# A change to a kernel

A Trainium2 kernel in raw Bass. Each change is traced through the code before it is run; then its result is given, and at the end why.

## The inputs

From the reference program:

~~~python
D_MODEL = 1024
BATCH = 1
SEQ = 256
DEPTH = 2
DEC_BATCH = 8
DEC_SEQ = 4
PAST_LEN = 256
PAGE_SIZE = 128
HEAD_DIM = 64
N_HEADS_A = D_MODEL // HEAD_DIM
MOBA_BLOCK = 256
MOBA_TOPK = 3
MOBA_QCHUNK = 128
DIL_GROUPS = ((128, 1), (512, 4), (2048, 16))
N_GROUPS_B = len(DIL_GROUPS)
N_HEADS_B = D_MODEL // (2 * HEAD_DIM)
W_MAX = max(w for w, _ in DIL_GROUPS)
ROT_DIM = HEAD_DIM // 4
ROPE_THETA = 500000.0
ATTN_SCALE = HEAD_DIM ** -0.5
D_FF = 2816
N_EXPERTS = 8
TOP_K = 2
D_FF_EXPERT = 3584
MOE_BLOCK = 128
N_A_LAYERS = DEPTH // 2
N_B_LAYERS = DEPTH - N_A_LAYERS
N_DENSE = (DEPTH + 1) // 2
N_MOE = DEPTH // 2
RMS_EPS = 1e-6
kernel_name = 'yoco_moba_dilated_moe_step'
~~~

The reference program's inputs, by name, type and shape:

~~~text
x_prompt: float32 [1, 256, 1024]
x_sample: float32 [8, 4, 1024]
cache_a_k: float32 [1, 20, 128, 16, 64]
cache_a_v: float32 [1, 20, 128, 16, 64]
cache_b_k: float32 [8, 256, 8, 64]
cache_b_v: float32 [8, 256, 8, 64]
page_table: int32 [8, 2]
norm_attn_a: float32 [1, 1024]
w_qkv_a: float32 [1, 1024, 3072]
qnorm_a: float32 [1, 64]
knorm_a: float32 [1, 64]
w_o_a: float32 [1, 1024, 1024]
norm_kv_b: float32 [1024]
w_kv_b: float32 [1024, 1024]
knorm_b: float32 [64]
norm_attn_b: float32 [1, 1024]
w_q_b: float32 [1, 1024, 1536]
qnorm_b: float32 [1, 64]
w_o_b: float32 [1, 512, 1024]
norm_ffn: float32 [2, 1024]
w_gu_dense: float32 [1, 1024, 5632]
w_down_dense: float32 [1, 2816, 1024]
w_router: float32 [1, 1024, 8]
w_gu_moe: float32 [1, 8, 1024, 7168]
w_down_moe: float32 [1, 8, 3584, 1024]
~~~

## The kernel

This version passes the check below. Parts that the changes do not touch are left out, as marked.

~~~python
import concourse.bass as bass
from concourse import mybir
from contextlib import ExitStack
F32 = mybir.dt.float32
F32R = mybir.dt.float32r
I32 = mybir.dt.int32
ALU = mybir.AluOpType
ACT = mybir.ActivationFunctionType
AXX = mybir.AxisListType.X
AXXY = mybir.AxisListType.XY
P = 128
D = 1024
KD = D // P
SEQ = 256
NSEQ, QLEN = 8, 4
# ... lines 16 to 18 left out
PAGE = 128
NPHYS = 20
DH = 64
HA, HB, GB = 16, 8, 3
FF = 2816
KF = FF // P
NE = 8
FE = 3584
KE = FE // P
SCALE = DH ** -0.5
EPS = 1e-6
NEG = -1e30
TB = [(0, P), (P, P), (2 * P, NSAMP)]
PIECE = 2048
RAW = 6
RING = 12
SPL = 3
QKV_P, WO_P, GU_P, DN_P, KV_P, QB_P, WOB_P = 12, 4, 22, 16, 4, 6, 2
PRE = QKV_P + WO_P + GU_P + DN_P + KV_P + QB_P + WOB_P
CAP, NG = 96, 3
HALF_W = (512, 384)
EXP_GU = 32
DN_CHUNKS = [2] * 12 + [1] * 4
EXP_DN = len(DN_CHUNKS)
PER = EXP_GU + EXP_DN
# ... lines 44 to 49 stand in the diff
                  ("ones", P), ("slots", P), ("expert", NE * 3), ("over", 2 * NE * 2), ("row0", 3 * NE), ("extra", NE), ("fold", NE),
                  ("g_attn_a", KD), ("g_ffn0", KD), ("g_kv", KD), ("g_attn_b", KD), ("g_ffn1", KD),
                  ("qn_a", 1), ("kn_a", 1), ("qn_b", 1), ("kn_b", 1), ("eps", 1)):
    CONST[_name] = (_at, _at + _n)
    _at += _n
NCONST = _at
MASK_A = 384 + 2 * NSAMP
REGION = 98176
MASK_B = GB * 384 + 2 * GB * T
NBLK = NE + OVER
P_, S_ = "p", "s"
PARTNER = [*range(8, 16), *range(0, 8), *range(16, 32)]
UNITS_A = [(P_, 0), (S_, 0), (P_, 1), (S_, 1), (P_, 2), (S_, 2), (P_, 3), (P_, 4), (P_, 5), (S_, 3), (P_, 6), (P_, 7)]
UNITS_B = [(P_, 0), (S_, 0), (P_, 1), (S_, 1), (P_, 2), (P_, 3)]
def unit_jobs(units):
    jobs, of = [], []
    for kind, i in units:
        of.append(list(range(len(jobs), len(jobs) + (2 if kind == P_ else 1))))
        jobs += [(kind, 2 * i), (kind, 2 * i + 1)] if kind == P_ else [(kind, i)]
    return jobs, of
def build_program(nc, io):
    ctx = ExitStack()
    with ctx:
        def sb(name, shape, dt=F32):
            return ctx.enter_context(nc.sbuf_tensor(name, shape, dt))
        named = {}
        def sem(name):
            if name not in named:
                named[name] = ctx.enter_context(nc.semaphore(name))
            return named[name]
# ... lines 80 to 83 left out
        wexp = nc.alloc_sbuf_tensor_at("wexp", [P, RING, PIECE], F32, offset=nc.sbuf_base - 4 * RING * PIECE)
# ... lines 85 to 94 left out
        def con(name, rows=P):
            a, b = CONST[name]
            return cst[0:rows, a:b]
# ... lines 98 to 154 left out
        def score_unit(b, k, g):
            t = next(i for i, js in enumerate(b["of"]) if k in js)
            first, n = b["of"][t][0], len(b["of"][t])
            return b["ng"] * first + n * g + k - first
# ... lines 159 to 192 left out
        xgs = at("xgs", 89088, [P, D])
        out_toks = at("out_toks", 73728, [P, D])
        rw = sb("rw", [P, KD, NE])
# ... lines 196 to 209 left out
        h_rows = nc.dram_tensor("h_rows", (NBLK + 1, CAP, D), F32, kind="Internal").ap()
        o_rows = nc.dram_tensor("o_rows", (NBLK + 1, CAP, D), F32, kind="Internal").ap()
        h_flat, o_flat = (x.rearrange("b s d -> (b s) d") for x in (h_rows, o_rows))
        def whole(rows, i):
            return rows[i].rearrange("s d -> (s d)").rearrange("(p n) -> p n", p=P)
        def block_rows(rows, n):
            return rows[bass.ds(n, 1)].rearrange("b s d -> (b s) d")
        T_E, T_H, T_N = 0, OVER + 1, 2 * OVER + 2
        pgt = sb("pgt", [1, 2 * NSEQ], I32)
# ... lines 219 to 224 left out
        W += [cols(io["w_qkv_a"][0], 256 * i, 256) for i in range(QKV_P)]
        W += [cols(io["w_o_a"][0], 256 * i, 256) for i in range(WO_P)]
        for i in range(GU_P // 2):
            W += [cols(io["w_gu_dense"][0], o + 256 * i, 256) for o in (0, FF)]
        for i in range(DN_P):
            W += [cols(io["w_down_dense"][0][1408 * (i % 2):1408 * (i % 2 + 1), :], P * (i // 2), P)]
        W += [cols(io["w_kv_b"], 256 * i, 256) for i in range(2)]
        W += [cols(io["w_q_b"][0], 256 * i, 256) for i in range(QB_P)]
        W += [cols(io["w_kv_b"], 512 + 256 * i, 256) for i in range(2)]
        W += [cols(io["w_o_b"][0], 512 * i, 512) for i in range(WOB_P)]
        assert len(W) == PRE and PRE % RAW == 0 and PRE % SPL == 0 and PER % RING == 0 and RING == RAW + 2 * SPL
        raw_loaded = [sem(f"raw_loaded{i}") for i in range(RAW)]
        exp_loaded = raw_loaded + [sem(f"exp_loaded{i}") for i in range(RAW, RING)]
# ... lines 238 to 294 left out
        def key_load(eng, b, n):
# ... lines 296 to 303 left out
            if b is A:
                for j in range(2):
                    pg = eng.value_load(pgt[0:1, 2 * seq + j:2 * seq + j + 1], min_val=0, max_val=NPHYS - 1)
                    eng.dma_start(b["keys"][slot][:, :, P * j:P * j + P],
                                  io["cache_a_k"][bass.ds(pg, 1), lo:lo + 512, :].rearrange("a (c p) n -> p (a c) n", p=P)).then_inc(loaded, 16)
            else:
                eng.dma_start(b["keys"][slot][:, :, 0:PAST], io["cache_b_k"][seq].rearrange("(c p) n -> p c n", p=P)).then_inc(loaded, 32)
# ... lines 311 to 316 left out
            ins.then_inc(sem(f"new_keys_{tg}"), 1)
        def query_block(eng, copy, b, gr):
            tg, nj, ng, groups = b["tag"], b["nj"], b["ng"], b["nj"] // 4
            if gr == 0:
                eng.wait_ge(sem(f"qblk_{tg}"), 1)
                eng.wait_ge(sem(f"finished_{tg}"), b["nrot"])
            else:
                eng.wait_ge(sem(f"scored_{tg}"), sample_scored(b, groups - 1))
            for g in range(ng):
                for r in range(2):
                    n, step = 4 * b["qrow"], b["qrow"] + 8
                    blk = b["qblk"][64 * r:64 * r + 64, g * n:g * n + n + 32].rearrange("p (s x) -> p s x", x=step)[:, :, 0:b["qrow"]]
                    ins = copy(blk.rearrange("p s (j c) -> p s j c", c=32)[:, :, :, QLEN * r:QLEN * r + QLEN],
                                        b["qT"][64 * r:64 * r + 64, g * nj:(g + 1) * nj, SEQ + 16 * gr:SEQ + 16 * gr + 16]
                                        .rearrange("p j (s q) -> p s j q", q=QLEN))
            ins.then_inc(sem(f"qblk_{tg}"), 1)
        @block.sync
        def _(eng):
            eng.dma_start(cst[:, G0:NCONST], io["const"][:, G0:NCONST]).then_inc(sem("gains_loaded"), 16)
            eng.dma_start(xT[:, :, :], io["xT"]).then_inc(sem("x_loaded"), 16)
            eng.dma_start(cst[:, F0:F0 + P], io["const"][:, F0:F0 + P]).then_inc(sem("sum_loaded"), 16)
            for p in range(2):
                load_piece(eng, p, W[p])
            for lo, hi in ((0, F0), (F0 + P, G0)):
                eng.dma_start(cst[:, lo:hi], io["const"][:, lo:hi]).then_inc(sem("const_loaded"), 16)
# ... lines 342 to 348 stand in the diff
                load_piece(eng, p, W[p])
            for n in range(2, 5):
                key_load(eng, A, n)
            eng.wait_ge(sem("normed_a"), A["nv"])
            for n in range(5, 2 * A["nj"]):
                key_load(eng, A, n)
            eng.wait_ge(sem("scored_a"), sample_scored(A, A["nj"] // 2 - 1))
            for p in range(P_WO + 2, P_WO + WO_P):
                load_piece(eng, p, W[p])
            eng.wait_ge(sem("spv_done_a"), 2 * A["nj"])
            for p in range(P_WO + WO_P, PRE):
                load_piece(eng, p, W[p])
                if p == P_DN:
                    eng.wait_ge(sem("zeros_ready"), 1)
                    eng.dma_start(whole(o_rows, NBLK), zeros[:, :, :].rearrange("p r d -> p (r d)")).then_inc(sem("out_stored"), 16)
            def expert_piece(e, q):
                lo, hi = P * EXP_AT[q], P * EXP_AT[q + 1]
                return io["w_moe"][bass.ds(e, 1), lo:hi].rearrange("e (p n) -> p e n", p=P)
            def expert_load(n, q, e):
                slot, size = q % RING, EXP_SIZE[q % PER]
                eng.dma_start(wexp[:, slot:slot + 1, 0:size], expert_piece(e, q % PER)).then_inc(exp_loaded[slot], 16)
            for q in range(2):
                eng.wait_ge(pieces_split, PRE - RAW + q + 1)
                expert_load(0, q, 0)
            for n in range(4):
                key_load(eng, B, n)
            eng.wait_ge(sem("normed_b"), B["nv"])
            for n in range(4, 2 * B["nj"]):
                key_load(eng, B, n)
            eng.wait_ge(sem("scored_b"), sample_scored(B, 0))
            eng.wait_ge(sem("spv_done_b"), 2 * B["nj"])
            for q in range(2, RING):
                if q < RAW:
                    eng.wait_ge(pieces_split, PRE - RAW + q + 1)
# ... lines 383 to 404 stand in the diff
            with eng.If(over == 0):
                expert_loads(NE - 1, NE - 1, None, None, last=True)
            with eng.Else():
                with eng.Fori(0, OVER) as t:
                    e = entry(bass.ds(t + T_E, 1), NE - 1)
                    e_next = entry(bass.ds(t + T_E + 1, 1), NE - 1)
                    h_next = entry(bass.ds(t + T_H + 1, 1), NBLK - 1)
                    expert_loads(t + NE - 1, e, e_next, h_next)
                expert_loads(OVER + NE - 1, NE - 1, None, None, last=True)
            for i in range(6):
                c, half = i // 2, i % 2
                t0, w = TB[c]
                eng.wait_ge(sem("y_added"), i + 1)
                eng.dma_start(io["y"][t0:t0 + w, 512 * half:512 * half + 512], xtok[0:w, c, 512 * half:512 * half + 512])\
                    .then_inc(sem("y_stored"), 16)
# ... lines 420 to 430 stand in the diff
            def sine(b, r):
                eng.wait_ge(sem(f"shuffled_{b['tag']}"), r + 1)
                nc.gpsimd.tensor_tensor(sq[:, 5 + r % 3], sq[:, 5 + r % 3], con("sin"), ALU.mult).then_inc(sem(f"waved_{b['tag']}"), 1)
            def store_keys(b, out):
                k0 = 8 if b is A else 0
                for half in range(2):
                    lo, hi = b["nj"] // 2 * half, b["nj"] // 2 * (half + 1)
                    eng.wait_ge(sem(f"finished_{b['tag']}"), k0 + hi)
                    eng.dma_start(out[P * lo:P * hi, :].rearrange("(j p) t -> p j t", p=P), b["kT"][:, lo:hi, :])\
                        .then_inc(sem(f"k_stored_{b['tag']}"), 16)
            def clear_queries(b):
                nc.gpsimd.memset(b["qblk"][:, :], 0.0).then_inc(sem(f"qblk_{b['tag']}"), 1)
            def store_values(b, out):
                eng.wait_ge(sem(f"vtok_done_{b['tag']}"), b["nj"])
                eng.dma_start(out[0:SEQ, :].rearrange("(b p) n -> p b n", p=P), b["vtok"][:, 0:2, :]).then_inc(sem(f"v_stored_{b['tag']}"), 16)
                eng.dma_start(out[SEQ:T, :], b["vtok"][0:NSAMP, 2, :]).then_inc(sem(f"v_stored_{b['tag']}"), 16)
            def value_load(b, n):
                tg, slot = b["tag"], n % b["vring"]
                z, groups = n // 4, b["nj"] // 4
                seq, lo = 4 * (z // groups) + n % 4, 512 * (z % groups)
                loaded = sem(f"vraw_loaded{z}")
                if n >= b["vring"]:
                    eng.wait_ge(sem(f"spv_done_{tg}"), n - b["vring"] + 1)
                elif b["vraw_after"][slot] is not None:
                    eng.wait_ge(pieces_split, last_piece(b, b["vraw_after"][slot]) + 1)
                if b is A:
                    for j in range(2):
                        pg = eng.value_load(pgt[0:1, 2 * seq + j:2 * seq + j + 1], min_val=0, max_val=NPHYS - 1)
                        eng.dma_start(b["vraw"][slot][:, j, :], io["cache_a_v"][0][bass.ds(pg, 1), :, lo:lo + 512]
                                      .rearrange("a p n -> p (a n)")).then_inc(loaded, 16)
                else:
                    eng.dma_start(b["vraw"][slot], io["cache_b_v"][seq].rearrange("(j p) n -> p j n", p=P)).then_inc(loaded, 32)
            eng.wait_ge(sem("const_loaded"), 32)
            for r in range(A["nrot"]):
                cosine(A, r)
                sine(A, r)
                if 8 <= r < 12:
                    value_load(A, r - 8)
            for n in range(4, A["vring"]):
                value_load(A, n)
            store_keys(A, io["ak"])
            eng.wait_ge(sem("vtok_turned_a"), 4)
            clear_queries(A)
            for n in range(A["vring"], 2 * A["nj"]):
                value_load(A, n)
            store_values(A, io["av"])
            def norm_add(tag, before):
                for k in range(1, KD):
                    if k == 1:
                        eng.wait_ge(sem("norm_squared"), norm_count(tag, 0) - KD // 2)
                    else:
# ... lines 482 to 488 stand in the diff
            for i in range(NBLK + 1):
                eng.dma_start(whole(h_rows, i), zeros[:, :, :].rearrange("p r d -> p (r d)")).then_inc(sem("cleared"), 16)
            for i in range(NE, NBLK):
                eng.dma_start(whole(o_rows, i), zeros[:, :, :].rearrange("p r d -> p (r d)")).then_inc(sem("cleared"), 16)
            norm_add("norm_b", KD - 1)
            eng.wait_ge(sem("added_dn"), KD)
            eng.wait_ge(sem("out_stored"), 16)
            eng.wait_ge(sem("cleared"), 16 * (NBLK + 1 + OVER))
            eng.dma_start(B["mask"][:, :], io["mask_b"]).then_inc(sem("mask_loaded_b"), 16)
            for r in range(B["nrot"]):
                cosine(B, r)
                sine(B, r)
                if r == 12:
                    store_keys(B, io["bk"])
            eng.wait_ge(sem("gained_b"), B["nrot"])
            clear_queries(B)
            for n in (3, 4, 0, 1, 2):
                value_load(B, n)
            query_block(eng, nc.gpsimd.tensor_copy, B, 0)
            eng.wait_ge(sem("qblk_b"), 2)
            eng.wait_ge(pieces_split, B["pieces"] + (B["nrot"] + B["nv"]) // 2 + 2)
            new_keys(eng, nc.gpsimd.tensor_copy, B, 0)
            eng.wait_ge(sem("new_keys_b"), 1)
            def add_groups(k):
# ... lines 513 to 520 left out
            z1 = B["jobs"].index((S_, 1))
            z0 = B["jobs"].index((S_, 0))
            for k in range(len(B["jobs"])):
                if k == z0:
                    new_keys(eng, nc.gpsimd.tensor_copy, B, 1)
                    eng.wait_ge(sem("new_keys_b"), 2)
                    query_block(eng, nc.gpsimd.tensor_copy, B, 1)
                    eng.wait_ge(sem("qblk_b"), 3)
                add_groups(k)
                if k == z1 + 1:
                    for n in range(B["vring"], 2 * B["nj"]):
                        value_load(B, n)
            store_values(B, io["bv"])
            for k in range(1, KD):
                if k == 1:
                    eng.wait_ge(sem("row_squared"), 1)
                else:
                    eng.wait_ge(sem("row_added"), k - 1)
                eng.wait_ge(sem("row_squared"), k + 1)
                nc.gpsimd.tensor_tensor(sq[:, 0], sq[:, 0], sq[:, k], ALU.add).then_inc(sem("row_added"), 1)
            eng.wait_ge(sem("rows_ready"), 6)
            eng.wait_ge(sem("route_ready"), 2)
            for c in range(3):
                w = TB[c][1]
                for i in range(2):
# ... lines 546 to 551 stand in the diff
                    nc.gpsimd.indirect_dma_start(mixed[i][0:w, c, :], None, o_flat,
                                                 bass.IndirectOffsetOnAxis(ap=rowi[0:w, 2 + i, c:c + 1], axis=0)).then_inc(sem("rows_moved"), 16)
            for b in "ab":
                eng.wait_ge(sem(f"k_stored_{b}"), 32)
                eng.wait_ge(sem(f"v_stored_{b}"), 32)
        @block.tensor
        def _(eng):
            eng.wait_ge(sem("sum_loaded"), 16)
            def take(p):
                eng.wait_ge(pieces_split, p + 1)
            def norm_sum(tag, k):
                if k < KD // 2:
                    eng.wait_ge(sem("norm_squared"), k + 1)
                else:
                    eng.wait_ge(sem("x_squared"), k - KD // 2 + 1)
                ins = nc.tensor.matmul(ps[7][:, 0:T], con("featsum"), sq[:, k], start=k == 0, stop=k == KD - 1)
                if k == KD - 1:
                    ins.then_inc(sem("norm_summed"), 1)
            def norm_total(tag, added):
                eng.wait_ge(sem("norm_added"), added)
                nc.tensor.matmul(ps[NORM_BANK[tag]][:, 0:T], con("featsum"), sq[:, 0], start=True, stop=True).then_inc(sem("norm_summed"), 1)
            def first_tile():
                eng.wait_ge(hi_ready, 1)
                for k in range(KD):
                    eng.wait_ge(sem("norm_lo_ready"), norm_count("norm_a", k))
# ... lines 577 to 777 left out
            def residual(p0, tiles, tag, b, early=False):
                kn, xh, xl, tg = b["nj"], b["ohi"], b["olo"], b["tag"]
                per, groups = tiles[1], kn // 4
                first = 4 * (groups - 1)
                for m in range(2) if early else range(KD):
# ... lines 783 to 789 left out
                    for k in range(first) if early else range(first if m < 2 else 0, kn):
# ... lines 791 to 919 left out
            def take_expert(n, q):
                before = PRE // RAW if q % RING < RAW else 0
                eng.wait_ge(exp_loaded[q % RING], 16 * (PER // RING) * n + 16 * (before + q // RING + 1))
            def gate_or_up(n, q):
# ... lines 924 to 926 left out
                for r in range(NG):
                    for j in range(4):
                        ins = nc.tensor.matmul(ps[NG * part + r][32 * j:32 * j + 32, 0:wd], xg[:, r, 32 * k:32 * k + 32],
                                               wexp[:, q % RING, wd * j:wd * j + wd], start=k == 0, stop=k == KD - 1)
                ins.then_inc(pieces_used, 1)
            def expert_begin(n):
                eng.wait_ge(sem("xg_ready"), n + 1)
                for q in range(8):
                    gate_or_up(n, q)
            def expert(n, last=False):
                for q in range(8, EXP_GU):
                    if q == 8:
                        eng.wait_ge(sem("x_rows"), 6)
                    if q == 16:
                        eng.wait_ge(sem("silu_done"), 6 * n + NG)
                    if q == 24:
                        eng.wait_ge(sem("gated_up"), 6 * n + NG)
                    gate_or_up(n, q)
                    if last and q == 8:
                        eng.wait_ge(sem("out_copied"), n + 1)
                        one_hot_turn(0)
                        one_hot_turn(1)
                    if last and q == 11:
                        one_hot_turn(2)
                kk = 0
                for dq in range(EXP_DN):
                    q = EXP_GU + dq
                    take_expert(n, q)
                    if dq == 0:
                        eng.wait_ge(sem("act_ready"), 6 * n + NG)
                        eng.wait_ge(sem("out_copied"), n + 1)
                        if last:
                            eng.wait_ge(sem("pmt_copied"), NG)
                    for k in range(DN_CHUNKS[dq]):
                        if kk == 16:
                            eng.wait_ge(sem("act_ready"), 6 * n + 2 * NG)
                        for r in range(NG):
                            for j in range(4):
                                ins = nc.tensor.matmul(ps[6 + r // 2][32 * j:32 * j + 32, 256 * (r % 2):256 * (r % 2) + 256], act[:, r, 32 * kk:32 * kk + 32],
                                                       wexp[:, q % RING, k * D + 256 * j:k * D + 256 * j + 256],
                                                       start=kk == 0 and r != 1, stop=kk == KE - 1, skip_group_check=r < 2)
                        kk += 1
                    ins.then_inc(pieces_used, 1)
# ... lines 970 to 974 left out
            for n in range(NE - 1):
                expert(n)
# ... lines 977 to 979 left out
            with eng.If(over == 0):
                expert(NE - 1, last=True)
                scatter()
            with eng.Else():
                with eng.Fori(0, OVER) as t:
                    expert(t + NE - 1)
                    expert_begin(t + NE)
                expert(OVER + NE - 1, last=True)
                scatter()
        @block.scalar
        def _(eng):
# ... lines 991 to 1178 left out
            split_upto(PRE - 1)
            for k in range(KD):
                eng.wait_ge(sem("added_wob"), k + 1)
                nc.scalar.activation(sq[:, k], xT[:, k], ACT.Square).then_inc(sem("row_squared"), 1)
                if k == 4:
                    nc.scalar.activation(qs[:, 0:1], eps, ACT.Sqrt)
            eng.wait_ge(sem("routed"), 1)
            nc.scalar.activation(lg, ps[6][:, 0:T], ACT.Copy).then_inc(sem("logits_copied"), 1)
            eng.wait_ge(sem("mst_ready"), 1)
            eng.wait_ge(sem("rows_summed"), 1)
            nc.scalar.activation(mst[:, 0:2, 1], ps[5][:, 0:2], ACT.Sqrt, bias=eps, scale=1.0 / D)
            nc.scalar.activation(mst[0:NSAMP, 2, 1:2], ps[5][0:NSAMP, 2:3], ACT.Sqrt, bias=con("eps", NSAMP), scale=1.0 / D).then_inc(sem("column_ready"), 1)
            eng.wait_ge(sem("row_factor"), 1)
            for i in range(6):
                half, c = i % 2, i // 2
                w = TB[c][1]
                eng.wait_ge(sem("gained_turned"), i + 1)
                nc.scalar.activation(htok[0:w, c, 512 * half:512 * half + 512], ps[HN_BANK[i]][0:w, :], ACT.Copy, scale=mst[0:w, c, 2:3])\
                    .then_inc(sem("rows_ready"), 1)
            def copy_raw(i):
                half, c = i % 2, i // 2
                w = TB[c][1]
                eng.wait_ge(sem("x_turned"), i + 1)
                nc.scalar.activation(xtok[0:w, c, 512 * half:512 * half + 512], ps[X_BANK[i]][0:w, :], ACT.Copy).then_inc(sem("x_rows"), 1)
            def out_copy(i, tag):
# ... lines 1204 to 1210 stand in the diff
                    if half == 1:
                        eng.wait_ge(sem("gated_up"), 6 * n + r + 1)
# ... lines 1213 to 1219 stand in the diff
                        ins = nc.scalar.activation(out_toks[32 * r:32 * r + 32, 256 * j:256 * j + 256],
                                                   ps[6 + r // 2][row, 256 * (r % 2):256 * (r % 2) + 256], ACT.Copy)
                ins.then_inc(sem("out_copied"), 1)
                for r in range(NG):
                    silu(0, r)
                if last:
                    for r in range(NG):
                        eng.wait_ge(sem("one_hot_turned"), r + 1)
                        nc.scalar.activation(pmt4[:, r, :], ps[(6, 7, 6)[r]][:, 0:T], ACT.Copy).then_inc(sem("pmt_copied"), 1)
                for r in range(NG):
                    silu(1, r)
            for i in range(6):
                copy_raw(i)
# ... lines 1233 to 1239 stand in the diff
                expert(last, last=True)
                eng.wait_ge(pieces_used, PER * last + PER + PRE)
                eng.wait_ge(sem("last_stored"), 16)
                for i in range(2):
                    out_copy(i, "last_copied")
            with eng.If(over == 0):
                finish(NE - 1)
            with eng.Else():
                with eng.Fori(0, OVER) as t:
                    expert(t + NE - 1)
                finish(OVER + NE - 1)
        @block.vector
        def _(eng):
            eng.wait_ge(sem("gains_loaded"), 16)
            done = [0]
            def split_upto(p):
                while done[0] <= min(p, PRE - 1):
                    src = W[done[0]]
                    split_lo(eng, done[0], src.shape[1] * src.shape[2])
                    done[0] += 1
            steps = [0]
            def chain(ins):
                steps[0] += 1
                ins.then_inc(sem("vector_step"), 1)
                eng.wait_ge(sem("vector_step"), steps[0])
# ... lines 1265 to 1457 left out
                    for s in range(2):
                        t = 2 * i + s
                        eng.wait_ge(tile_sem(tiles_gu, 4 * i + 2 + s), tile_count(tiles_gu, 4 * i + 2 + s))
                        if t >= 4:
                            eng.wait_ge(sem("act_lo"), t - 3)
                        V.tensor_tensor(gate_u[:, t % 4], ps[4 * ((i + 1) % 2) + 2 + s][:, 0:T], rs[:, 0], ALU.mult).then_inc(sem("up_normed"), 1)
                        eng.wait_ge(sem("silued"), t + 1)
                        eng.wait_ge(sem("up_normed"), t + 1)
                        V.tensor_tensor(gate_u[:, t % 4], gate_s[:, t % 4], gate_u[:, t % 4], ALU.mult).then_inc(sem("gated"), 1)
                if i >= 1:
                    for s in range(2):
                        t = 2 * (i - 1) + s
                        eng.wait_ge(sem("act_hi"), t + 1)
                        V.tensor_tensor(gl[:, t], gate_u[:, t % 4], gh[:, t].bitcast(F32), ALU.subtract).then_inc(sem("act_lo"), 1)
            for m in range(KD):
                split_upto(P_DN + 2 * m + 3)
                eng.wait_ge(pieces_used, P_DN + 2 * m + 2)
                add_tile(m, "dn")
                norm_gain("norm_b", "g_kv", m)
                norm_lo("norm_b", m, hh, hl)
            eng.wait_ge(sem("norm_lo_ready"), norm_count("norm_b", KD - 1))
            for k in range(KD):
                norm_gain("norm_b2", "g_attn_b", k)
            for k in range(KD):
                norm_lo("norm_b2", k, hh2, hl2)
# ... lines 1483 to 1489 stand in the diff
            V.memset(pslot[:, :, :], 0.0)
            V.memset(ovf[:, 1, :], 1.0)
            V.memset(tabf[:, :], NE - 1.0)
            V.memset(sel[:, :, :], 0.0)
            chain(V.memset(mst[:, :, :], 1.0))
            V.memset(mst[:, :, 0], 0.0).then_inc(sem("mst_ready"), 1)
            for m in range(KD):
                eng.wait_ge(tile_sem(tiles_wob, m), tile_count(tiles_wob, m))
                add_tile(m, "wob")
                V.tensor_scalar(hn[:, m], xT[:, m], cst[:, g1 + m:g1 + m + 1], None, ALU.mult).then_inc(sem("x_gained"), 1)
            def s3(i, rows=P):
                return sel[0:rows, i, :].rearrange("p (c e) -> p c e", e=NE)
            def bc(col):
                return mst[:, :, col:col + 1].to_broadcast([P, 3, NE])
            iota = con("expert").rearrange("p (c e) -> p c e", e=NE)
            def first_max(src, top, onehot):
                chain(V.tensor_reduce(mst[:, :, top], s3(src), AXX, ALU.max))
                chain(V.tensor_tensor(s3(2), s3(src), bc(top), ALU.is_ge))
                chain(V.scalar_tensor_tensor(out=s3(3), in0=s3(2), scalar=-64.0, in1=iota, op0=ALU.mult, op1=ALU.add))
                chain(V.tensor_reduce(mst[:, :, 7], s3(3), AXX, ALU.min))
                chain(V.tensor_tensor(s3(onehot), s3(3), bc(7), ALU.is_equal))
            eng.wait_ge(sem("logits_turned"), 1)
            V.tensor_copy(sel[:, 1, 0:16], ps[7][:, 0:16])
            chain(V.tensor_copy(sel[0:NSAMP, 1, 16:24], ps[7][0:NSAMP, 16:24]))
            first_max(1, 5, 4)
# ... lines 1515 to 1564 left out
            V.transpose(xg[:, 2, :], ps[FIRST_BANKS[1]][:, 0:256]).then_inc(sem("xg_ready"), 1)
# ... lines 1566 to 1572 left out
            V.scalar_tensor_tensor(out=ovf[:, 3, 0:NE], in0=starts, scalar=float(CAP), in1=con("extra"), op0=ALU.mult, op1=ALU.add)
            V.tensor_tensor(s3(10), pslot[:, :, :], con("row0").rearrange("p (c e) -> p c e", e=NE), ALU.add)
            chain(V.tensor_scalar(s3(8), pslot[:, :, :], CAP + 0.5, None, ALU.is_gt))
            chain(V.tensor_tensor(s3(8), s3(8), ovf[:, 3, 0:NE].unsqueeze(1).to_broadcast([P, 3, NE]), ALU.mult))
            chain(V.tensor_tensor(s3(10), s3(10), s3(8), ALU.add))
            V.tensor_tensor(s3(8), s3(4), s3(10), ALU.mult)
            chain(V.tensor_tensor(s3(9), s3(5), s3(10), ALU.mult))
            V.tensor_reduce(rowf[:, 0, :], s3(8), AXX, ALU.add)
            chain(V.tensor_reduce(rowf[:, 1, :], s3(9), AXX, ALU.add))
            chain(V.tensor_scalar(rowf[:, 2:4, :], rowf[:, 0:2, :], float(CAP), None, ALU.add))
            V.tensor_copy(rowi.rearrange("p k c -> p (k c)"), rowf.rearrange("p k c -> p (k c)")).then_inc(sem("route_ready"), 1)
            chain(V.tensor_reduce(tabf[:, T_N:T_N + 1], ov(0), AXX, ALU.max))
            V.tensor_scalar(tabf[:, T_N:T_N + 1], tabf[:, T_N:T_N + 1], float(OVER), None, ALU.mult)
            chain(V.tensor_tensor(fours(0), four(ov(2)), cst[:, j0:j0 + OVER].unsqueeze(2).to_broadcast([P, OVER, 16]), ALU.is_equal))
            chain(V.tensor_tensor(fours(0), fours(0), four(ov(0)), ALU.mult))
            chain(V.tensor_reduce(ovf[:, 4, 0:OVER], fours(0), AXX, ALU.add))
            chain(V.tensor_tensor(fours(80), fours(0), four(ov_e), ALU.mult))
            chain(V.tensor_reduce(ovf[:, 5, 0:OVER], fours(80), AXX, ALU.add))
            V.tensor_scalar(tabf[:, T_E:T_E + OVER], ovf[:, 5, 0:OVER], NE - 1.0, None, ALU.add)
            V.memset(tabf[:, T_H + OVER:T_H + OVER + 1], NBLK - 1.0)
            chain(V.scalar_tensor_tensor(out=ovf[:, 6, 0:OVER], in0=cst[:, j0:j0 + OVER], scalar=-(OVER + 1.0), in1=ovf[:, 4, 0:OVER],
                                         op0=ALU.add, op1=ALU.mult))
            chain(V.tensor_scalar(tabf[:, T_H:T_H + OVER], ovf[:, 6, 0:OVER], NBLK - 1.0, None, ALU.add))
            V.tensor_copy(tab[:, :], tabf[:, :]).then_inc(sem("route_ready"), 1)
            eng.wait_ge(sem("column_ready"), 2)
            chain(V.tensor_scalar(mst[:, :, 5], mst[:, :, 4], 1.0, None, ALU.add))
            chain(V.reciprocal(mst[:, :, 6], mst[:, :, 5]))
            chain(V.tensor_tensor(mst[:, :, 7], mst[:, :, 6], mst[:, :, 4], ALU.mult))
# ... lines 1601 to 1607 stand in the diff
                    V.transpose(act[:, r, 32 * k0:32 * k0 + wd], am[:, r, 0:wd]).then_inc(sem("act_ready"), 1)
                def gate_up(half, r):
                    wd = HALF_W[half]
                    eng.wait_ge(sem("silu_done"), 6 * n + NG * half + r + 1)
                    eng.wait_ge(pieces_used, PER * n + PRE + 16 * half + 16)
                    if half == 1 or not first:
                        eng.wait_ge(sem("act_ready"), 6 * n + NG * half)
                    V.tensor_tensor(am[:, r, 0:wd], sg[:, r, 0:wd], ps[NG + r][:, 0:wd], ALU.mult).then_inc(sem("gated_up"), 1)
                if last:
                    one_hot_last()
                for half in range(2):
                    if half == 1 and last:
                        eng.wait_ge(sem("rows_moved"), 192)
                        eng.wait_ge(sem("x_rows"), 6)
                        eng.wait_ge(sem("route_ready"), 4)
                        for i in range(6):
                            add_mixed(i // 3, i % 3)
                    for r in range(NG):
                        gate_up(half, r)
                    for r in range(NG):
# ... lines 1628 to 1640 stand in the diff
            with eng.If(over == 0):
                expert(NE - 1, last=True)
                for i in range(6):
                    add_rows(i)
            with eng.Else():
                steps[0] = before_last
                with eng.Fori(0, OVER) as t:
                    expert(t + NE - 1)
                expert(OVER + NE - 1, last=True)
                for i in range(6):
                    add_rows(i)
def constants():
    import numpy as np
    c = np.zeros((P, NCONST), np.float32)
    def put(name, a):
        lo, hi = CONST[name]
        c[:, lo:hi] = a
    i = np.arange(P)
    put("ident", np.eye(P))
    side = i // DH
    put("headsum", (side[:, None] == np.arange(32)[None, :]) / DH)
    put("headspread", i[:, None] % 32 == side[None, :])
    put("featsum", np.full((P, P), 1.0 / D))
    half = DH // 8
    cos, sin = np.ones((P, T), np.float32), np.zeros((P, T), np.float32)
# ... lines 1666 to 1678 left out
    put("expert", np.tile(np.arange(NE), 3)[None, :] * np.ones((P, 1)))
    over = np.concatenate([np.repeat(np.arange(NE), 2) - (NE - 1.0), np.tile([1.0 * CAP, 2.0 * CAP], NE)])
    put("over", over[None, :] * np.ones((P, 1)))
    block = np.where(np.arange(NE) < NE - 1, np.arange(NE), NBLK - 1)
    put("row0", np.tile(1.0 * CAP * block - 1.0, 3)[None, :] * np.ones((P, 1)))
    put("extra", (1.0 * CAP * (NE - 3 - block))[None, :] * np.ones((P, 1)))
# ... lines 1685 to 1710 left out
    return tuple(np.where(m, 0.0, NEG).astype(np.float32) for m in (ma, mb))
# ... lines 1712 to 1722 left out
def kernel(x_prompt, x_sample, cache_a_k, cache_a_v, cache_b_k, cache_b_v, page_table,
           norm_attn_a, w_qkv_a, qnorm_a, knorm_a, w_o_a,
           norm_kv_b, w_kv_b, knorm_b, norm_attn_b, w_q_b, qnorm_b, w_o_b,
           norm_ffn, w_gu_dense, w_down_dense, w_router, w_gu_moe, w_down_moe):
# ... lines 1727 to 1740 left out
    arrays = dict(
# ... lines 1742 to 1744 left out
        page_table=np.asarray(page_table).reshape(1, 2 * NSEQ), w_qkv_a=w_qkv_a, w_o_a=w_o_a, w_kv_b=w_kv_b, w_q_b=w_q_b,
        w_o_b=w_o_b, w_gu_dense=w_gu_dense, w_down_dense=w_down_dense, w_router=w_router,
        w_moe=expert_weights(np.asarray(w_gu_moe)[0], np.asarray(w_down_moe)[0]))
    arrays = {f"in_{k}": np.ascontiguousarray(v) for k, v in arrays.items()}
    io = {k[3:]: nc.dram_tensor(k, v.shape, mybir.dt.from_np(v.dtype), kind="ExternalInput").ap() for k, v in arrays.items()}
    for name, shape in (("y", (T, D)), ("ak", (HA * DH, T)), ("av", (T, HA * DH)), ("bk", (HB * DH, T)), ("bv", (T, HB * DH))):
        io[name] = nc.dram_tensor(f"out_{name}", shape, F32, kind="ExternalOutput").ap()
    build_program(nc, io)
# ... lines 1753 to 1760 left out
~~~

## The check

Each version is built for the chip and then run in the instruction-level simulator with its race detector on. The run must end, and the outputs must be finite and agree with the reference within bounds. A version can fail by a data race, a semaphore race, a deadlock, NaN or inf, wrong values, a read of memory that it has not written, or a refusal by the build. The simulator fills memory that was never written with NaN and refuses most reads of bytes that still belong to an earlier tile. The race detector takes semaphore waits and drains, with what follows from them, as order. Queue order serves between TensorE's matmuls and transposes, except in the row-tile case below; on another engine it does not order a compute instruction's write after an earlier compute instruction's read, whatever the distance. It also counts as data races, when nothing orders them, two engines on one PSUM bank and 32-partition quadrant, reads included; two matmuls from different row tiles of one tiling mode into one bank and quadrant; and two Pool instructions in which different Q7 cores both read or both write the same 16 partitions, the cores being counted from each operand's start partition. A wait on an engine's compute instruction covers its earlier compute instructions. Most reads of SBUF or PSUM bytes last written under another tensor's name are refused, padding included.

## Change 1, to the kernel above

~~~diff
--- before.py
+++ after.py
@@ -44,6 +44,7 @@
 EXP_SIZE = [2048] * 16 + [1536] * 16 + [1024 * c for c in DN_CHUNKS]
 EXP_AT = [sum(EXP_SIZE[:q]) for q in range(PER + 1)]
 OVER = 5
+POOLED = NE - 2
 CONST = {}
 _at = 0
 for _name, _n in (("ident", P), ("headsum", 32), ("headspread", P), ("featsum", P), ("cos", T), ("sin", T), ("before", P),
@@ -342,7 +343,7 @@
             for p in range(2, RAW):
                 load_piece(eng, p, W[p])
             eng.dma_start(A["mask"][:, :], io["mask_a"]).then_inc(sem("mask_loaded_a"), 16)
-            eng.wait_ge(sem("pages_loaded"), 16)
+            eng.wait_ge(sem("pool_loaded"), 16)
             for n in range(2):
                 key_load(eng, A, n)
             for p in range(RAW, P_WO + 2):
@@ -383,22 +384,22 @@
                 else:
                     eng.wait_ge(pieces_used, PRE - SPL + (q - RAW) % SPL + 1 if q < RAW + SPL else PRE)
                 expert_load(0, q, 0)
-            def expert_loads(n, e, e_next, h_next, last=False):
+            def expert_loads(n, e, e_next, h_next, last=False, rows=True):
                 for q in range(RING, PER if last else PER + RING):
                     eng.wait_ge(pieces_used, PER * n + PRE + q - RING + 1)
                     expert_load(n, q, e if q < PER else e_next)
-                    if q == RING + 2:
+                    if q == RING + 2 and rows:
                         eng.wait_ge(sem("out_copied"), n + 1)
                         eng.dma_start(block_rows(o_rows, n), out_toks[0:CAP, :])\
                             .then_inc(sem("last_stored" if last else "out_stored"), 16)
-                    if q == 20 and not last:
+                    if q == 20 and rows and not last:
                         eng.wait_ge(sem("rows_moved"), 96)
                         eng.wait_ge(sem("xg_ready"), n + 1)
                         eng.dma_start(xgs[:, :], h_flat[bass.ds(h_next * CAP, P), :]).then_inc(sem("xg_loaded"), 16)
             def entry(at, most):
                 return eng.value_load(tab[0:1, at], min_val=0, max_val=most)
             for n in range(NE - 2):
-                expert_loads(n, n, n + 1, n + 1)
+                expert_loads(n, n, n + 1, n + 1, rows=False)
             eng.wait_ge(sem("route_ready"), 3)
             over = entry(slice(T_N, T_N + 1), OVER)
             expert_loads(NE - 2, NE - 2, entry(slice(T_E, T_E + 1), NE - 1), entry(slice(T_H, T_H + 1), NBLK - 1))
@@ -420,11 +421,11 @@
             eng.wait_ge(sem("y_stored"), 96)
         @block.gpsimd
         def _(eng):
-            eng.dma_start(pgt[0:1, :], io["page_table"]).then_inc(sem("pages_loaded"), 16)
+            eng.dma_start(pgt[0:1, :], io["page_table"]).then_inc(sem("pool_loaded"), 16)
             eng.wait_ge(sem("x_loaded"), 16)
             for k in range(KD // 2, KD):
                 nc.gpsimd.tensor_tensor(sq[:, k], xT[:, k], xT[:, k], ALU.mult).then_inc(sem("x_squared"), 1)
-            eng.wait_ge(sem("pages_loaded"), 16)
+            eng.wait_ge(sem("pool_loaded"), 16)
             def cosine(b, r):
                 eng.wait_ge(sem(f"gained_{b['tag']}"), r + 1)
                 nc.gpsimd.tensor_tensor(b["dest"][r], b["gained"][r % 4], con("cos"), ALU.mult).then_inc(sem(f"waved_{b['tag']}"), 1)
@@ -482,7 +483,7 @@
                         eng.wait_ge(sem("norm_added"), before + k - 1)
                     eng.wait_ge(sem("norm_squared"), norm_count(tag, k) - KD // 2)
                     nc.gpsimd.tensor_tensor(sq[:, 0], sq[:, 0], sq[:, k], ALU.add).then_inc(sem("norm_added"), 1)
-            eng.dma_start(rw[:, :, :], io["w_router"][0].rearrange("(k p) e -> p k e", p=P)).then_inc(sem("router_loaded"), 16)
+            eng.dma_start(rw[:, :, :], io["w_router"][0].rearrange("(k p) e -> p k e", p=P)).then_inc(sem("pool_loaded"), 16)
             norm_add("norm_f", 0)
             nc.gpsimd.memset(zeros[:, :, :], 0.0).then_inc(sem("zeros_ready"), 1)
             eng.wait_ge(sem("zeros_ready"), 1)
@@ -546,6 +547,12 @@
                     nc.gpsimd.indirect_dma_start(h_flat, bass.IndirectOffsetOnAxis(ap=rowi[0:w, i, c:c + 1], axis=0),
                                                  htok[0:w, c, :], None).then_inc(sem("rows_moved"), 16)
             eng.wait_ge(sem("rows_moved"), 96)
+            for n in range(POOLED):
+                eng.wait_ge(sem("xg_ready"), n + 1)
+                eng.dma_start(xgs[:, :], h_flat[(n + 1) * CAP:(n + 1) * CAP + P, :]).then_inc(sem("pool_loaded"), 16)
+                eng.wait_ge(sem("out_copied"), n + 1)
+                eng.dma_start(o_rows[n], out_toks[0:CAP, :]).then_inc(sem("block_stored"), 16)
+            eng.wait_ge(sem("block_stored"), 16 * POOLED)
             eng.wait_ge(sem("last_stored"), 16)
             for i in range(2):
                 for c, (t0, w) in enumerate(TB):
@@ -1204,7 +1211,7 @@
                 r0, nr = 2 * i, 2 - i
                 nc.scalar.activation(out_rows[:, r0:r0 + nr, :].rearrange("p r d -> p (r d)"), ps[6 + i][:, 0:256 * nr], ACT.Copy)\
                     .then_inc(sem(tag), 1)
-            def expert(n, last=False):
+            def expert(n, last=False, pooled=False):
                 def silu(half, r):
                     wd = HALF_W[half]
                     eng.wait_ge(pieces_used, PER * n + PRE + 16 * half + 8)
@@ -1213,7 +1220,12 @@
                     nc.scalar.activation(sg[:, r, 0:wd], ps[r][:, 0:wd], ACT.Silu).then_inc(sem("silu_done"), 1)
                 nc.scalar.activation(qs[:, 0:1], eps, ACT.Silu)
                 eng.wait_ge(pieces_used, PER * n + PRE)
-                eng.wait_ge(sem("out_stored"), 16 * n + 16)
+                if pooled:
+                    eng.wait_ge(sem("out_stored"), 16)
+                    if n > 0:
+                        eng.wait_ge(sem("block_stored"), 16 * n)
+                else:
+                    eng.wait_ge(sem("out_stored"), 16 * (n - POOLED) + 16)
                 for r in range(NG):
                     for j in range(4):
                         row = slice(32 * j, 32 * j + 32)
@@ -1233,7 +1245,8 @@
             eng.wait_ge(sem("mst_ready"), 2)
             nc.scalar.activation(mst[:, :, 4], mst[:, :, 3], ACT.Exp).then_inc(sem("column_ready"), 1)
             for n in range(NE - 1):
-                expert(n)
+                expert(n, pooled=n < POOLED)
+            eng.wait_ge(sem("block_stored"), 16 * POOLED)
             eng.wait_ge(sem("route_ready"), 3)
             over = eng.value_load(tab[0:1, T_N:T_N + 1], min_val=0, max_val=OVER)
             def finish(last):
@@ -1483,7 +1496,7 @@
             project(B, tiles_b)
             attend(B)
             split_upto(PRE - 1)
-            eng.wait_ge(sem("router_loaded"), 16)
+            eng.wait_ge(sem("pool_loaded"), 32)
             g1 = CONST["g_ffn1"][0]
             chain(V.memset(rwg[:, :, :], 0.0))
             V.tensor_tensor(rwg[:, :, 0:NE], rw[:, :, :], cst[:, g1:g1 + KD].unsqueeze(2).to_broadcast([P, KD, NE]), ALU.mult).then_inc(sem("router_scaled"), 1)
@@ -1601,7 +1614,7 @@
             V.tensor_tensor(s3(2), s3(4), bc(6), ALU.mult)
             chain(V.tensor_tensor(s3(3), s3(5), bc(7), ALU.mult))
             V.tensor_tensor(gslot[:, :, :], s3(2), s3(3), ALU.add).then_inc(sem("route_ready"), 1)
-            def expert(n, first=False, last=False):
+            def expert(n, first=False, last=False, pooled=False):
                 def turn(half, r):
                     wd, k0 = HALF_W[half], 16 * half
                     eng.wait_ge(sem("gated_up"), 6 * n + NG * half + r + 1)
@@ -1628,13 +1641,16 @@
                         turn(half, r)
                 if not last:
                     eng.wait_ge(pieces_used, PER * n + PRE + EXP_GU)
-                    eng.wait_ge(sem("xg_loaded"), 16 * n + 16)
+                    if pooled:
+                        eng.wait_ge(sem("pool_loaded"), 16 * n + 48)
+                    else:
+                        eng.wait_ge(sem("xg_loaded"), 16 * (n - POOLED) + 16)
                     for r in range(NG):
                         for j in range(4):
                             ins = V.transpose(xg[32 * j:32 * j + 32, r, :], xgs[32 * r:32 * r + 32, 256 * j:256 * j + 256])
                     ins.then_inc(sem("xg_ready"), 1)
             for n in range(NE - 1):
-                expert(n, first=n == 0)
+                expert(n, first=n == 0, pooled=n < POOLED)
             eng.wait_ge(sem("route_ready"), 3)
             over = eng.value_load(tab[0:1, T_N:T_N + 1], min_val=0, max_val=OVER)
             before_last = steps[0]
~~~

### Trace

**Step 1. The diff in order.**
- `POOLED = NE - 2`, so 6.
- Sync's wait before `key_load`: `pages_loaded` becomes `pool_loaded`, value 16.
- `expert_loads` gains `rows=True`. With `rows=False` it skips the `o_rows` store and the `xgs` load. The loop over n = 0..5 passes `rows=False`.
- Pool's page-table DMA and Pool's own wait use `pool_loaded`.
- The router DMA increments `pool_loaded` instead of `router_loaded`.
- Pool gets a loop n = 0..5: load `xgs` (`pool_loaded`), store `out_toks` to `o_rows[n]` (`block_stored`), then a wait for 96.
- Scalar `expert` gains `pooled`, with new waits before the writes of `out_toks`. The caller passes `pooled=n < POOLED`, and a `block_stored` wait follows its loop.
- Vector's router wait becomes `pool_loaded` 32.
- Vector `expert` gains `pooled`, with new waits before it reads `xgs`.

**Step 2. Can different increments meet the `pool_loaded` waits?**
The page DMA brings it to 16. Pool itself passes `eng.wait_ge(sem("pool_loaded"), 16)` before it issues the router DMA, so the router's 16 cannot mix with the pages' 16. Sync's wait for 16 therefore implies the pages.

Vector waits for 32, which needs pages and router in full. The first `xgs` load is issued after `xg_ready` 1. Vector raises that long after its own wait for 32, so no load's partial increments can stand in for the router's. Each DMA increments by 16, as the Trainium skill requires. This closes.

**Step 3. Counts for the `xgs` loads.**
- n = 0: Pool waits for `xg_ready` 1 and loads h rows 96..223. `pool_loaded` goes to 48. Vector's `expert(0)` waits for 16·0 + 48 = 48, transposes, and `xg_ready` becomes 2.
- n = 3: Pool waits for `xg_ready` 4, and `pool_loaded` goes to 96. Vector waits for 96.
- n = 5: Pool waits for `xg_ready` 6, and `pool_loaded` goes to 128. Vector waits for 128, and `xg_ready` becomes 7.
- n = 6: Vector is not pooled and waits for `xg_loaded` 16·0 + 16 = 16. Sync's `expert_loads(6, ...)` has `rows=True`, and its load waits for `xg_ready` 7.

So every load starts after the transposes of the preceding one, on both queues, and at most one load is in flight. The handover of `xgs` from Pool to Sync is ordered by `xg_ready` 7.

**Step 4. Is the data in h ready, and is the Pool DMA legal?**
`eng.wait_ge(sem("rows_moved"), 96)` precedes the loop, so the six scatters have landed. The rows reach at most 6·96 + 128 = 704, inside 14·96. Both sides are fp32 with no cast. `xgs` is [128, 1024], and `o_rows[n]` is [96, 1024] against `out_toks[0:CAP, :]`. These are plain SBUF/DRAM DMAs.

The first load no longer waits for `pieces_used`, which implied `x_rows` 6 through Tensor's q == 8. Whether an earlier tenant of the bytes at 89088 relied on that cannot be told, since the layout lines are left out.

**Step 5. Deadlock?**
Pool's trip 0 needs `out_copied` 1. Scalar gives it after `pieces_used` PRE and `out_stored` 16, the latter from Sync's zero store of `o_rows[NBLK]`. Trip 1 needs `xg_ready` 2, which needs load 0, issued earlier. Scalar's `expert(1)` needs `block_stored` 16, from store 0. Nothing points backwards, and Sync's `rows=False` trips wait only for `pieces_used`.

At the tail, Pool waits for `block_stored` 96, then `last_stored`, as the later gathers need. No cycle appears.

**Step 6. Who guards `out_toks` against overwriting?**
Scalar's `expert(n)` writes `out_toks`, then raises `out_copied` to n + 1. The store of trip n reads it after that. The next `expert(n + 1)` must wait for store n.

- n = 0: `out_stored` 16 only. There is no earlier row store.
- n = 1: `block_stored` 16, so store 0 has landed.
- n = 3: `block_stored` 48, so stores 0..2 have landed.
- n = 5: `block_stored` 80, so stores 0..4 have landed.
- n = 6: `pooled=n < POOLED` is False. The branch is `eng.wait_ge(sem("out_stored"), 16 * (n - POOLED) + 16)`, which is 16.

For n = 6, what does 16 prove? `out_stored` got its first 16 from the zero store during the dense layer. Sync's first row store now belongs to n = 6 and comes after `out_copied` 7. So the wait is already met and says nothing about store 5.

**Step 7. Does another line order store 5 before the writes of `expert(6)`?**
Store 5 is `eng.dma_start(o_rows[n], out_toks[0:CAP, :]).then_inc(sem("block_stored"), 16)` with n = 5, issued after `out_copied` 6. Only `block_stored` 96 reports its completion.

That wait stands on Pool after its loop, and on Scalar as `eng.wait_ge(sem("block_stored"), 16 * POOLED)`, after `for n in range(NE - 1)`. The loop includes n = 6, so Scalar's wait is reached after `expert(6)` has written.

Other waits of `expert(6)` before its copies: `pieces_used` PER·6 + PRE. This says Tensor finished block 5. Tensor's chain goes through Sync's weight loads, `xg_ready`, `act_ready` and `out_copied` 6, and none of them waits for `block_stored`.

Could `pool_loaded` 128 cover it? Load 5 is issued before store 5, so its completion says nothing about the later DMA. The Trainium skill's DMA page states that the completion semaphore's full count is the order an author has, and that queue placement is no substitute.

So the DMA's read of `out_toks[0:96]` and Scalar's `ACT.Copy` into `out_toks[32 * r:32 * r + 32, ...]` for r = 0..2 touch the same bytes with nothing ordering them. In time, store 5 probably ends well before block 5 does, so the values may well come out right. A detector that goes by semaphores still sees no order.

**Step 8. Remaining places.**
- Scalar n = 7: `out_stored` 16·1 + 16 = 32, meaning the zero store plus Sync's store 6. This is correct, and overflow trips keep adding 16 each.
- Vector n = 7 and beyond in overflow: `xg_loaded` 16·(n − 6) + 16 matches Sync's counts.
- `block_stored` increments: store n + 1 follows `out_copied` n + 2, which follows Scalar's `block_stored` 16(n + 1) for n + 1 ≤ 5. At most one store is in flight, so the counts are unambiguous.

**Step 9. Weighing.**
The merged semaphore, the load counts and the handover of `xgs` hold. The handover of `out_toks` at n = 6 does not: the wait that would cover store 5 is placed one trip too late. The missing edge is absent on every schedule, with or without overflow blocks. The unseen layout under `xgs` is only a possibility and ranks below. The forecast is a data race on `out_toks` between Pool's store of trip 5 and Scalar's copies in `expert(6)`.

Verdict before the run: it fails with a data race (chance of passing: 4 in 100).

### Result

The version failed with a data race.

~~~text
RaceCondition: Single-core race (core 0)
WRITE(out_toks_119) without proper synchronization with prior op READ(out_toks_119) that updates block_stored to 96, but this WRITE only waited on block_stored >= 80. The prior op is SDMA packets on SWDGE queue 0 (qPoolDynamic) engines 0,1,2,3,4,5,6,7,8,9,10,11,12,13,14,15 (#87 on engine 0).
Prior Instruction I-3044 :  PL DMACopy wait:S[out_copied]>=6 out=[dt.float32@o_rows_set+491520:[[1024, 96], [1, 1024]]] in=[dt.float32@out_toks_119_set:[[1024, 96], [1, 1024]]] queue=qPoolDynamic mode=Copy oob_is_err=True cce_op=AluOpType.bypass single_packet=False ant_dge_precooked=False  update:S[block_stored]+=16
Current Instruction I-16289 : ACT Activation wait:S[out_stored]>=16 out=[dt.float32@out_toks_119_set:[[1024, 32], [1, 256]]] in=[dt.float32@psum_set+3072:[[4096, 32], [1, 256]], 0, 1, 0] func=ActivationFunctionType.Copy 
~~~

## Trying a fix

Steps 6 and 7 found this fault. The prior READ is Pool's store of trip 5 (offset 491520 = 5·96·1024), completing `block_stored` at 96. Scalar's WRITE in `expert(6)` knows only 80 from `expert(5)`; its own wait is `out_stored` 16. The wait for 96 must precede that trip's copies.

~~~diff
--- before.py
+++ after.py
@@ -1246,6 +1246,7 @@
             nc.scalar.activation(mst[:, :, 4], mst[:, :, 3], ACT.Exp).then_inc(sem("column_ready"), 1)
             for n in range(NE - 1):
+                if n == POOLED:
+                    eng.wait_ge(sem("block_stored"), 16 * POOLED)
                 expert(n, pooled=n < POOLED)
-            eng.wait_ge(sem("block_stored"), 16 * POOLED)
             eng.wait_ge(sem("route_ready"), 3)
             over = eng.value_load(tab[0:1, T_N:T_N + 1], min_val=0, max_val=OVER)
~~~

Scalar now sees all six Pool stores before `expert(6)` writes `out_toks`, and from trip 7 on `out_stored` 32 covers Sync's store 6. Store 5 needs `xg_ready` 6, which Vector's `expert(4)` gives, and `out_copied` 6, which Scalar's `expert(5)` gives, so the earlier wait closes no cycle. No count changes. A second fault could still lie after trip 6, in the handover of `xgs` to Sync or in the tail, but the recounted waits there hold, so the risk is small. Chance of passing: 93 in 100.

The patched version passed the check.

The pass confirms that Scalar's wait for `block_stored` 96 before `expert(6)` closes the fault; the patched version was not run on a chip. The patch cures it and only moves a wait that Scalar already had. It keeps all of the change; ahead of the copies, only the small `ACT.Silu` activation into `qs[:, 0:1]` and the waits for `pieces_used` and `out_stored` at the head of `expert(6)` now stand behind store 5. The wait could also stand directly before the copies.

## Why change 1 failed

By the DMA page of the Trainium skill, a DMA is known to be done when its semaphore's full count has arrived. The message names the count that was missing, 96, and nothing else that Scalar waited for before the copies of `expert(6)` came after store 5's read. Before the change, `16 * n + 16` gave `out_stored` 112 at n = 6: the zero store plus stores 0 to 5. On a chip the store to `o_rows[5]` could read rows that `expert(6)` has already overwritten. A whole expert block lies between, so damage is possible but likely rare (not run).

The trace in hindsight. The forecast of the trace was right. Steps 6 and 7 decided it, and the message names the same two operations. Recounted: `pool_loaded` 48, 96 and 128 for loads 0, 3 and 5; h rows up to 704 of 1344; `out_stored` 32 at n = 7. One sentence of step 7 is too broad: `out_copied` 6 does come after Scalar's wait for `block_stored` 80 in `expert(5)`. What holds is that nothing in that chain waits for 96, so the conclusion stands. Step 4 left a doubt about earlier tenants of the bytes of `xgs`, resting on left-out layout lines. The patched version keeps that load and passes, which settles the doubt for the check, not for a chip.

To carry over. When part of a loop's DMA stores moves to another queue and semaphore, check the first trip after the switch: its write to the shared buffer must be ordered after the last moved store, by a wait for the semaphore that store now raises or by a wait on something that follows it.
